# A change to a kernel

A Trainium2 kernel in Tile. Each change is traced through the code before it is run; then its result is given, and at the end why.

## The inputs

From the reference program:

~~~python
D_MODEL = 1024
BATCH = 1
SEQ = 1024
DEPTH = 1
MIX_WIDTH = D_MODEL
GDN_WIDTH = MIX_WIDTH // 2
GDN_HEAD_DIM = 64
GDN_HEADS = GDN_WIDTH // GDN_HEAD_DIM
GDN_CHUNK = 64
CONV_K = 5
SGU_WIDTH = MIX_WIDTH - GDN_WIDTH
SGU_GROUPS = 4
SGU_GROUP_DIM = SGU_WIDTH // SGU_GROUPS
SGU_CHUNK = 128
FF_DIM = 4 * D_MODEL
EPS = 1e-6
SPLIT_SIZES = (GDN_WIDTH, GDN_WIDTH, GDN_WIDTH, GDN_WIDTH,
               GDN_HEADS, GDN_HEADS, GDN_HEADS, GDN_HEADS,
               SGU_WIDTH, SGU_WIDTH)
SPLIT_POINTS = tuple(int(s) for s in np.cumsum(SPLIT_SIZES)[:-1])
IN_COLS = sum(SPLIT_SIZES)
kernel_name = "hybrid_gdn_sgu_encoder_block"
_first_inputs = setup_inputs
_narrow_inputs = setup_inputs
~~~

The reference program's inputs, by name, type and shape:

~~~text
x: float32 [1, 1024, 1024]
norm_mix: float32 [1, 1024]
w_in: float32 [1, 1024, 3104]
conv_w: float32 [1, 5, 1536]
a_log_fwd: float32 [1, 8]
dt_bias_fwd: float32 [1, 8]
a_log_bwd: float32 [1, 8]
dt_bias_bwd: float32 [1, 8]
gdn_norm: float32 [1, 64]
sgu_v_norm: float32 [1, 4, 128]
sgu_w: float32 [1, 4, 128, 128]
sgu_b: float32 [1, 4, 128]
sgu_out_norm: float32 [1, 4, 128]
w_out: float32 [1, 1024, 1024]
norm_ffn: float32 [1, 1024]
w_ff1: float32 [1, 1024, 4096]
w_ff2: float32 [1, 4096, 1024]
norm_final: float32 [1024]
~~~

## The kernel

This version passes the check below. Parts that the changes do not touch are left out, as marked.

~~~python
import math
from contextlib import ExitStack
import numpy as np
import concourse.bass as bass
import concourse.tile as tile
from concourse import mybir
from concourse._compat import with_exitstack
F32 = mybir.dt.float32
F32R = mybir.dt.float32r
I32 = mybir.dt.int32
AF = mybir.ActivationFunctionType
ALU = mybir.AluOpType
AX = mybir.AxisListType
PSUM = bass.MemoryType.PSUM
DRAM = bass.MemoryType.DRAM
P = 128
S = 1024
D = 1024
NT = D // P
NB = S // P
NH = 8
DH = 64
# ... lines 23 to 47 stand in the diff
        mm(ps, lh, rl, start=False, stop=False)
        mm(ps, ll, rh, start=False, stop=stop)
    def load_w(self, src, shape, raw_pool, w_pool, tag="w"):
        nc = self.nc
        raw = raw_pool.tile([P] + shape, F32, tag="raw", name="raw", bufs=2)
        nc.sync.dma_start(raw, src)
        w = w_pool.tile([P, 2] + shape, F32R, tag=tag, name="w", bufs={"w": 3, "wo": 2, "w1": 2, "w2": 5, "sguw": 1}[tag])
        nc.scalar.copy(w[:, 0], raw)
        lo = nc.gpsimd if tag in ("w", "sguw") else nc.vector
        lo.tensor_tensor(w[:, 1], raw, w[:, 0].bitcast(F32), ALU.subtract)
        return w
# ... lines 59 to 72 stand in the diff
        self.convw = sm[:, 8:68].rearrange("p (c t) -> p c t", t=5)
        self.sgub = sm[:, 68:72]
# ... lines 75 to 80 stand in the diff
        self.cg = cp.tile([P, 2, NPAIR, NB, 2], F32, name="cg")
        self.eg = cp.tile([P, 2, NPAIR, NB, 2], F32, name="eg")
        self.kd = cp.tile([P, 2, NPAIR, NB, 2], F32, name="kd")
# ... lines 84 to 171 stand in the diff
        ba = self.beta
        e = gp.tile(n, F32, name="ge")
        for r in range(2):
# ... lines 175 to 179 left out
        nc.scalar.activation(e, e, AF.Exp, scale=-1.0)
# ... lines 181 to 214 left out
        for r in range(2):
            h = slice(r * 64, r * 64 + 64)
            nc.scalar.activation(self.gl[h].rearrange("p q b t c -> p (q b t) c"),
                                 tot[h, r].rearrange("p c k -> p k c"), AF.Exp)
        pt = self.psg()
        nc.tensor.transpose(pt[:, :P], self.cg.rearrange("p r q b t -> p (r q b t)"), self.ident)
        row = gp.tile([P, 2, 64], F32, name="cgrow")
# ... lines 222 to 255 stand in the diff
            for b in range(4):
                nc.tensor.transpose(pt[:, b * P:(b + 1) * P], acc[:, (h * 4 + b) * P:(h * 4 + b + 1) * P], self.ident)
            if j == 2:
                nc.scalar.copy(tok[:, h * 4:h * 4 + 4].rearrange("p b c -> p (b c)"), pt)
            else:
# ... lines 261 to 286 stand in the diff
            rd = self.row_d[c, :, ps].rearrange("r k i -> r (k i)")
# ... lines 288 to 324 stand in the diff
        nc.vector.transpose(bl, bu.rearrange("p r u -> p (r u)"))
        nc.vector.scalar_tensor_tensor(X, X, -1.0, bl.unsqueeze(1).broadcast_to([P, 32, 32]), ALU.mult, ALU.mult)
        for k in range(30, 0, -1):
            m = 31 - k
            t = tkp.tile([P, 240], F32, tag="lt", name="lt", bufs=2)
            tv = t[:, :m * k].rearrange("p (c r) -> p c r", r=k)
# ... lines 331 to 342 stand in the diff
            for u in range(16):
                for q in (0, 2):
                    nc.tensor.matmul(py[q * 32 + 32:q * 32 + 64, u * 32:u * 32 + 32],
                                     n[q * 32:q * 32 + 32, g * 16 + u, 32:64], VT[q * 32:q * 32 + 32, g * 16 + u],
                                     start=True, stop=True)
# ... lines 348 to 353 stand in the diff
            qs = slice(q * 32, q * 32 + 32)
            q0 = slice(q * 32 - 32, q * 32)
            for u in range(16):
                nc.tensor.matmul(ph[q0, u * 32:u * 32 + 32], yt[qs, u], V[qs, u], start=True, stop=True)
# ... lines 358 to 450 stand in the diff
        self.gi += 1
        qk = gp.tile([P, 2, 2, DH], F32, tag="qk", name="qk")
        vke = gp.tile([P, 2, 3, DH], F32, tag="vke", name="vke")
# ... lines 454 to 462 left out
        n4 = [P, 2, 2, DH]
# ... lines 464 to 467 left out
        for c in range(2):
            h = slice(c * 64, c * 64 + 64)
            nc.gpsimd.tensor_tensor(Kr[h, :, :, c * 64:c * 64 + 64], qk[h, 1].unsqueeze(1).broadcast_to(m4),
                                    self.kd[h, :, p, b].unsqueeze(3).broadcast_to(m4), ALU.mult)
        gI = gp.tile([P, 4, DH], F32, tag="gI", name="gI")
# ... lines 473 to 478 stand in the diff
            for t in range(2):
                nc.tensor.matmul(pu[:, (r * 2 + t) * P:(r * 2 + t + 1) * P], Tr[:, r, t],
                                 vke[:, t, 0:2 + r:1 + r], start=True, stop=True)
        nc.scalar.copy(uw.rearrange("p r t i -> p (r t i)"), pu)
        for l, ps in ((Kr, pp), (Ar, pa)):
# ... lines 484 to 495 left out
        oa = st["oacc"][:, b].rearrange("p (t d) -> p t d", d=DH)
# ... lines 497 to 499 left out
        for t in range(2):
            nc.tensor.transpose(pt[:, t * P:(t + 1) * P], kw[:, t].rearrange("p r d -> p (r d)"), self.ident)
            nc.tensor.transpose(pt[:, 256 + t * P:384 + t * P], qe[:, t].rearrange("p r d -> p (r d)"), self.ident)
# ... lines 503 to 511 stand in the diff
        ch = lambda x, h, k: x[h, k // 2, k % 2]
        mt = lambda h, k, t: st["MT"][h, k // 2, t, (k % 2) * 64:(k % 2) * 64 + 64]
        nc.gpsimd.memset(s[F, 0], 0.0)
        nc.gpsimd.memset(s[B, NC - 1], 0.0)
        nc.vector.tensor_copy(s[F, 1], ch(st["Pst"], F, 0))
        nc.vector.tensor_copy(s[B, NC - 2], ch(st["Pst"], B, NC - 1))
        for k in range(1, NC - 1):
            j = NC - 1 - k
            pm = self.psg()
            for t in range(2):
                nc.tensor.matmul(pm[F, t * 64:t * 64 + 64], mt(F, k, t), s[F, k, t], start=True, stop=True)
                nc.tensor.matmul(pm[B, t * 64:t * 64 + 64], mt(B, j, t), s[B, j, t], start=True, stop=True)
# ... lines 524 to 531 stand in the diff
        for g in range(2):
            po = self.psg()
            for i in range(4):
                b = g * 4 + i
                for t in range(2):
                    for c in range(2):
                        nc.tensor.matmul(po[c * 64:c * 64 + 64, i * P + t * 64:i * P + t * 64 + 64],
                                         st["QT"][:, b, t, c * 64:c * 64 + 64], s[:, 2 * b + c, t],
# ... lines 540 to 558 stand in the diff
            for i in range(4):
# ... lines 560 to 572 stand in the diff
            for h in range(2):
                hs = slice(h * 512, h * 512 + 512)
                ps = self.psd()
                for i in range(len(cts)):
# ... lines 577 to 582 stand in the diff
            xp = self.pool("xf", 1, ctx, reuse_waits="tile")
            wp = self.pool("wf", 1, ctx, reuse_waits="tile")
# ... lines 585 to 598 stand in the diff
            for h in range(2):
                hs = slice(h * 512, h * 512 + 512)
                for dt in range(NT):
# ... lines 602 to 609 left out
            for c in range(NF // CH):
# ... lines 611 to 627 left out
                for n in range(2):
                    ns = slice(n * 512, n * 512 + 512)
                    w2 = [self.load_w(a["w2"][c * CH + i][:, ns], [512], wp, wp, tag="w2") for i in range(CH)]
                    for b in range(NB):
                        tb = slice(b * P, (b + 1) * P)
                        pf = ps2()
                        for i in range(CH):
                            self.mm3(pf, ff[i][:, 0, tb], ff[i][:, 1, tb], w2[i][:, 0], w2[i][:, 1], i == 0, i == CH - 1)
                        nc.vector.scalar_tensor_tensor(x1[b][:, ns], pf, r4[:, b:b + 1], x1[b][:, ns], ALU.mult,
# ... lines 637 to 646 stand in the diff
        dp = self.pool("scratch", 1, space=DRAM)
        self.z_d = dp.tile([NB, P, 512], F32, name="z_d")
        self.rs_d = dp.tile([S], F32, name="rs_d")
        self.row_d = dp.tile([2, 3, 64, 64], F32, name="row_d")
        self.tok_d = dp.tile([NPAIR, 3, P, NB * P], F32, name="tok_d")
        self.a_d = dp.tile([NPAIR, P, 32 * 64], F32, name="a_d")
# ... lines 653 to 664 stand in the diff
    Kern(tc, ctx, a, out).build()
def constants():
    i = np.arange(P)
    same = (i[:, None] // 64) == (i[None, :] // 64)
    f = np.float32
    j, k = i[:, None] % 64, np.arange(64)[None, :]
    pre = (same & (i[:, None] <= i[None, :])).astype(f)
    suf = (same & (i[:, None] >= i[None, :])).astype(f)
# ... lines 673 to 681 stand in the diff
    c = np.ascontiguousarray
    x = A["x"][0]
    w = A["w_in"][0]
# ... lines 685 to 688 left out
    r["wz"] = c(np.stack([dtile(w[:, 1536 + 272 * h:1808 + 272 * h], 2) for h in range(2)]))
    r["wqkv"] = c(np.stack([dtile(w[:, j * 512 + p * P:j * 512 + (p + 1) * P], 1)[0]
                            for p in range(NPAIR) for j in range(3)]))
    su, sv = w[:, 2080:2592], w[:, 2592:3104]
    r["ws"] = c(np.stack([dtile(np.concatenate([su[:, g * P:(g + 1) * P], sv[:, g * P:(g + 1) * P]], 1), 2)
                          for g in range(4)]))
    cw = A["conv_w"][0].reshape(5, 3, NPAIR, P).transpose(3, 2, 1, 0).reshape(P, 60)
    og = A["sgu_out_norm"][0].T
    r["small"] = c(np.concatenate([
        A["norm_mix"][0].reshape(NT, P).T, cw, A["sgu_b"][0].T, A["norm_ffn"][0].reshape(NT, P).T, og,
        np.tile(A["gdn_norm"][0], 2)[:, None]], 1))
# ... lines 700 to 721 left out
~~~

## The check

Each version is built for the chip and then run in the instruction-level simulator with its race detector on. The run must end, and the outputs must be finite and agree with the reference within bounds. A version can fail by a data race, a semaphore race, a deadlock, NaN or inf, wrong values, a read of memory that it has not written, or a refusal by the build. The simulator fills memory that was never written with NaN and refuses most reads of bytes that still belong to an earlier tile. Tile gives a tile its slot at its first write; tiles of one tag take their slots in the order in which the code first writes them, while other ready work may be reordered; a deadlock over slots is found when the kernel is built.

## Change 1, to the kernel above

~~~diff
--- before.py
+++ after.py
@@ -23,25 +23,41 @@
 NPAIR = NH // 2
 NF = 32
 EPS = 1e-6
-NEG = -3.0e38
 DBG = {}
 class Kern:
     def __init__(self, tc, ctx, a, out):
         self.tc, self.nc, self.ctx, self.a, self.out = tc, tc.nc, ctx, a, out
+        self.lanes, self.credit = {}, 0.0
+    def side(self, lane, *gens):
+        self.lanes.setdefault(lane, []).extend(gens)
+    def pump(self):
+        while self.credit > 0 and any(self.lanes.values()):
+            for q in list(self.lanes.values()):
+                while q:
+                    try:
+                        self.credit -= next(q[0])
+                        break
+                    except StopIteration:
+                        q.pop(0)
+        if not any(self.lanes.values()):
+            self.credit = min(self.credit, 0.0)
+    def weave(self, main):
+        for t in main:
+            self.credit += t
+            self.pump()
+    def drain(self):
+        while any(self.lanes.values()):
+            self.credit = 1.0
+            self.pump()
     def pool(self, name, bufs=1, ctx=None, **kw):
         return (ctx or self.ctx).enter_context(self.tc.tile_pool(name=name, bufs=bufs, **kw))
     def dbg(self, name, ap):
         if name in DBG:
             self.nc.sync.dma_start(DBG[name], ap)
-    def rsqrt(self, out, in_, scale, tmp, mul=1.0):
-        v = self.nc.vector
-        v.tensor_scalar(in_, in_, scale, EPS, ALU.mult, ALU.add)
-        v.tensor_scalar(out.bitcast(I32), in_.bitcast(I32), -0.5, 1597463007.0, ALU.mult, ALU.add)
-        for k in range(3):
-            m = mul if k == 2 else 1.0
-            v.tensor_tensor(tmp, out, out, ALU.mult)
-            v.scalar_tensor_tensor(tmp, tmp, -0.5 * m, in_, ALU.mult, ALU.mult)
-            v.scalar_tensor_tensor(out, tmp, 1.5 * m, out, ALU.add, ALU.mult)
+    def rsqrt(self, out, in_, scale=1.0, mul=1.0):
+        nc = self.nc
+        nc.gpsimd.tensor_scalar(in_, in_, scale / mul ** 2, EPS / mul ** 2, ALU.mult, ALU.add)
+        nc.gpsimd.tensor_tensor(out, in_, self.mhalf.broadcast_to(list(out.shape)), ALU.pow)
     def mm3(self, ps, lh, ll, rh, rl, start, stop):
         mm = self.nc.tensor.matmul
         mm(ps, lh, rh, start=start, stop=False)
@@ -59,14 +75,13 @@
     def consts(self):
         nc, a = self.nc, self.a
         cp = self.cp = self.pool("const")
-        c = cp.tile([P, 128 * 5 + 64 * 4], F32, name="cst")
+        c = cp.tile([P, 128 * 5 + 64 * 3], F32, name="cst")
         nc.sync.dma_start(c, a["cst"])
         self.ident = c[:, 0:128]
         self.tri = [c[:, 128:256], c[:, 256:384]]
         self.half = [c[:, 384:512], c[:, 512:640]]
-        self.mask_n = c[:, 640:704]
-        self.mask_a = c[:, 704:832].rearrange("p (r i) -> p r i", i=64)
-        self.i64 = c[:, 832:896]
+        self.mask_a = c[:, 640:768].rearrange("p (r i) -> p r i", i=64)
+        self.i64 = c[:, 768:832]
         sm = cp.tile([P, 8 + 60 + 4 + 8 + 4 + 1], F32, name="smallc")
         nc.sync.dma_start(sm, a["small"])
         self.nmix = sm[:, 0:8]
@@ -75,6 +90,8 @@
         self.nffn = sm[:, 72:80]
         self.ogain = sm[:, 80:84]
         self.gdng = sm[:, 84:85]
+        self.mhalf = cp.tile([P, 1], F32, name="mhalf")
+        nc.vector.memset(self.mhalf, -0.5)
         gr = cp.tile([P, 2, 16], F32, name="gater")
         nc.sync.dma_start(gr, a["gatep"].partition_broadcast(P))
         self.alog, self.dtb = gr[:, 0], gr[:, 1]
@@ -84,88 +101,109 @@
         self.gl = cp.tile([P, NPAIR, NB, 2, 2], F32, name="gl")
         self.beta = cp.tile([P, 2, NPAIR, NB, 2], F32, name="beta")
         self.rstd = cp.tile([P, NB], F32, name="rstd")
-    def phase1(self):
-        nc, tc, a = self.nc, self.tc, self.a
-        with ExitStack() as ctx:
-            xp = self.pool("xg", 1, ctx)
-            rawp = self.pool("rawp", 2, ctx)
-            wp = self.pool("wp", 3, ctx)
-            gp = self.pool("gatesp", 1, ctx)
-            ps = self.pool("ps1", 4, ctx, space=PSUM)
-            zctx = ExitStack()
-            zp = self.pool("zp", 1, zctx)
-            self.psd = lambda: ps.tile([P, 512], F32, tag="d", name="psd")
-            self.psg = lambda: ps.tile([P, 512], F32, tag="g", name="psg")
-            xh, xl = [], []
-            def load_x(dt):
-                raw = rawp.tile([P, S], F32, tag="raw", name="xraw")
-                nc.sync.dma_start(raw, a["xT"][dt])
-                h = xp.tile([P, S], F32R, name=f"xh{dt}")
-                l = xp.tile([P, S], F32R, name=f"xl{dt}")
-                g = self.nmix[:, dt:dt + 1]
-                nc.scalar.activation(h, raw, AF.Copy, scale=g)
-                nc.vector.scalar_tensor_tensor(l, raw, g, h.bitcast(F32), ALU.mult, ALU.subtract)
-                xh.append(h)
-                xl.append(l)
-            self.gp1 = gp
-            gt = zp.tile([P, NB, 32], F32, name="gt")
-            acc = [self.psd() for _ in range(4)] + [self.psg() for _ in range(4)]
-            zw = {}
-            for dt in range(NT):
-                if dt % 4 == 0:
-                    zw[1, dt // 4] = self.load_w(a["wz"][1, dt // 4], [4, 272], rawp, wp)
-                load_x(dt)
-                w = zw[1, dt // 4]
-                for b in range(NB):
-                    tb = slice(b * P, (b + 1) * P)
-                    self.mm3(acc[b][:, :272], xh[dt][:, tb], xl[dt][:, tb], w[:, 0, dt % 4], w[:, 1, dt % 4],
-                             dt == 0, dt == NT - 1)
-            zraw = zp.tile([P, NB, 272], F32, name="zraw")
+    def load_x(self, dt, xp, rawp):
+        nc = self.nc
+        raw = rawp.tile([P, S], F32, tag="raw", name="xraw")
+        nc.sync.dma_start(raw, self.a["xT"][dt])
+        h = xp.tile([P, S], F32R, name=f"xh{dt}")
+        l = xp.tile([P, S], F32R, name=f"xl{dt}")
+        g = self.nmix[:, dt:dt + 1]
+        nc.scalar.activation(h, raw, AF.Copy, scale=g)
+        nc.vector.scalar_tensor_tensor(l, raw, g, h.bitcast(F32), ALU.mult, ALU.subtract)
+        self.xh.append(h)
+        self.xl.append(l)
+    def tok_mm(self, ps, b, w, dts):
+        tb = slice(b * P, (b + 1) * P)
+        for dt in dts:
+            wd = w[dt // 4]
+            self.mm3(ps, self.xh[dt][:, tb], self.xl[dt][:, tb], wd[:, 0, dt % 4], wd[:, 1, dt % 4],
+                     dt == 0, dt == NT - 1)
+    def z_gates(self, xp, gp, zp):
+        nc, a, rawp, wp = self.nc, self.a, self.rawp, self.wp
+        gt = zp.tile([P, NB, 32], F32, name="gt")
+        acc = [self.psd() for _ in range(3)] + [self.psg() for _ in range(5)]
+        w1 = []
+        for dt in range(NT):
+            if dt % 4 == 0:
+                w1.append(self.load_w(a["wz"][1, dt // 4], [4, 272], rawp, wp))
+            self.load_x(dt, xp, rawp)
             for b in range(NB):
-                (nc.vector.tensor_copy if b % 2 else nc.scalar.copy)(zraw[:, b], acc[b][:, :272])
+                self.tok_mm(acc[b][:, :272], b, w1, [dt])
+        zraw = zp.tile([P, NB, 272], F32, name="zraw")
+        for b in range(NB):
+            (nc.vector.tensor_copy if b % 2 else nc.scalar.copy)(zraw[:, b], acc[b][:, :272])
+        w0 = [self.load_w(a["wz"][0, h], [4, 272], rawp, wp) for h in range(2)]
+        ss = zp.tile([P, NB], F32, name="ss")
+        for b in range(NB):
+            xr = rawp.tile([P, D], F32, tag="raw", name="xtok")
+            nc.sync.dma_start(xr, a["x"][b])
+            nc.scalar.activation(xr, xr, AF.Square, accum_out=ss[:, b:b + 1])
+        pz = {}
+        for b in range(2):
+            pz[b] = self.psd()
+            self.tok_mm(pz[b][:, :272], b, w0, range(NT))
+        self.rsqrt(self.rstd, ss, 1.0 / D)
+        rst = self.psg()
+        nc.tensor.transpose(rst[:NB, :P], self.rstd, self.ident)
+        rsr = zp.tile([NB, P], F32, name="rsr")
+        nc.vector.tensor_copy(rsr, rst[:NB, :P])
+        nc.sync.dma_start(self.rs_d.rearrange("(b t) -> b t", t=P), rsr)
+        self.rrow = gp.tile([P, S], F32, name="rrow")
+        nc.sync.dma_start(self.rrow, self.rs_d.partition_broadcast(P))
+        nc.vector.tensor_tensor(gt, zraw[:, :, 240:272], self.rstd.unsqueeze(2).broadcast_to([P, NB, 32]), ALU.mult)
+        for b in range(NB):
+            zt = zp.tile([P, 272], F32, tag="zt", name="zt", bufs=3)
+            nc.scalar.activation(zt, pz.pop(b)[:, :272], AF.Silu, scale=self.rstd[:, b:b + 1])
+            nc.sync.dma_start(self.z_d[b][:, 0:272], zt)
+            nc.scalar.activation(zraw[:, b, :240], zraw[:, b, :240], AF.Silu, scale=self.rstd[:, b:b + 1])
+            nc.sync.dma_start(self.z_d[b][:, 272:512], zraw[:, b, :240])
+            if b + 2 < NB:
+                pz[b + 2] = self.psd()
+                self.tok_mm(pz[b + 2][:, :272], b + 2, w0, range(NT))
+        self.gates(gt, zp)
+    def project(self):
+        nc = self.nc
+        late = []
+        for p in range(NPAIR):
+            cm = self.tkp.tile([P, 2, S], F32, tag="cm", name="cm")
+            for j in range(3):
+                w = self.load_w(self.a["wqkv"][p * 3 + j], [NT, P], self.rawp, self.wp)
+                x = self.cvp.tile([P, S + 4], F32, tag="cx", name="cx")
+                nc.gpsimd.memset(x[:, 0:2], 0.0)
+                nc.gpsimd.memset(x[:, S + 2:S + 4], 0.0)
+                for h in range(2):
+                    ps = self.psd()
+                    th = slice(h * 512, h * 512 + 512)
+                    for dt in range(NT):
+                        self.mm3(ps, w[:, 0, dt], w[:, 1, dt], self.xh[dt][:, th], self.xl[dt][:, th],
+                                 dt == 0, dt == NT - 1)
+                    late.append((self.evac_qkv, ps, x, h, p, j, cm))
+                    if len(late) > 1:
+                        f, *args = late.pop(0)
+                        f(*args)
+                    yield 5.2
+            w = [self.load_w(self.a["ws"][p, h], [4, 256], self.rawp, self.wp) for h in range(2)]
             for h in range(2):
-                zw[0, h] = self.load_w(a["wz"][0, h], [4, 272], rawp, wp)
-            ss = gp.tile([P, 2, NB], F32, name="ss")
-            for b in range(NB):
-                xr = rawp.tile([P, D], F32, tag="raw", name="xtok")
-                nc.sync.dma_start(xr, a["x"][b])
-                nc.scalar.activation(xr, xr, AF.Square, accum_out=ss[:, 0, b:b + 1])
-            self.rsqrt(self.rstd, ss[:, 0], 1.0 / D, ss[:, 1])
-            rst = self.psg()
-            nc.tensor.transpose(rst[:NB, :P], self.rstd, self.ident)
-            rsr = gp.tile([NB, P], F32, name="rsr")
-            nc.vector.tensor_copy(rsr, rst[:NB, :P])
-            nc.sync.dma_start(self.rs_d.rearrange("(b t) -> b t", t=P), rsr)
-            self.rrow = gp.tile([P, S], F32, name="rrow")
-            nc.sync.dma_start(self.rrow, self.rs_d.partition_broadcast(P))
-            nc.vector.tensor_tensor(gt, zraw[:, :, 240:272], self.rstd.unsqueeze(2).broadcast_to([P, NB, 32]),
-                                    ALU.mult)
-            for b in range(NB):
-                tb = slice(b * P, (b + 1) * P)
-                nc.scalar.activation(zraw[:, b, :240], zraw[:, b, :240], AF.Silu, scale=self.rstd[:, b:b + 1])
-                nc.sync.dma_start(self.z_d[b][:, 272:512], zraw[:, b, :240])
-                pz = self.psd()
-                for dt in range(NT):
-                    w = zw[0, dt // 4]
-                    self.mm3(pz[:, :272], xh[dt][:, tb], xl[dt][:, tb], w[:, 0, dt % 4], w[:, 1, dt % 4],
-                             dt == 0, dt == NT - 1)
-                zt = zp.tile([P, 272], F32, tag="zt", name="zt", bufs=3)
-                nc.scalar.activation(zt, pz[:, :272], AF.Silu, scale=self.rstd[:, b:b + 1])
-                nc.sync.dma_start(self.z_d[b][:, 0:272], zt)
-            self.gates(gt, zp)
-            zctx.close()
-            self.cvp = self.pool("cvp", 1, ctx, reuse_waits="tile")
-            self.tkp = self.pool("tkp", 1, ctx, reuse_waits="tile")
-            self.sgup = self.pool("sgup", 1, ctx, reuse_waits="tile")
-            self.sgu_init(rawp)
-            self.tbd = self.tkp.tile([P, 2 * NB * 2, 64], F32, name="tbd")
-            nc.gpsimd.memset(self.tbd, 0.0)
-            for p in range(NPAIR):
-                cm = self.tkp.tile([P, 2, S], F32, tag="cm", name="cm")
-                for j in range(3):
-                    self.qkv(p, j, xh, xl, rawp, wp, cm)
-                self.stage1(p, cm)
-                self.sgu(p, xh, xl, rawp, wp)
+                uv = self.sgup.tile([P, 4, 256], F32, tag="uv", name="uv", bufs=2)
+                for i in range(4):
+                    ps = self.psd()
+                    self.tok_mm(ps[:, :256], h * 4 + i, w, range(NT))
+                    late.append((self.evac_sgu, ps, uv, i, p, h))
+                    f, *args = late.pop(0)
+                    f(*args)
+                    yield 2.6
+        for f, *args in late:
+            f(*args)
+    def evac_qkv(self, ps, x, h, p, j, cm):
+        self.nc.vector.tensor_tensor(x[:, 2 + h * 512:514 + h * 512], ps, self.rrow[:, h * 512:h * 512 + 512],
+                                     ALU.mult)
+        if h == 1:
+            self.side("conv", self.conv(p, j, x, cm))
+    def evac_sgu(self, ps, uv, i, g, h):
+        b = h * 4 + i
+        self.nc.scalar.activation(uv[:, i], ps[:, :256], AF.Gelu, scale=self.rstd[:, b:b + 1])
+        if i == 3:
+            self.side("sgu", self.sgu(g, h, uv))
     def gates(self, gt, gp):
         nc = self.nc
         n = [P, NB, 16]
@@ -222,34 +260,26 @@
         nc.vector.tensor_copy(row, pt[:, :P].rearrange("p (c i) -> p c i", c=2))
         neg = gp.tile([P, 2, 64], F32, name="cgneg")
         nc.vector.tensor_scalar(neg[64:128], row[64:128], -1.0, None, ALU.mult)
-        self.ncg = self.gp1.tile([P, 2, NPAIR, NB, 2], F32, name="ncg")
+        self.ncg = self.cp.tile([P, 2, NPAIR, NB, 2], F32, name="ncg")
         nc.vector.tensor_copy(self.ncg[:, 0], self.cg[:, 0])
         nc.vector.tensor_scalar(self.ncg[:, 1], self.cg[:, 1], -1.0, None, ALU.mult)
         for c in range(2):
             for k, src in enumerate((row[0:64], neg[64:128], row[64:128])):
                 nc.sync.dma_start(self.row_d[c, k], src[:, c])
-    def qkv(self, p, j, xh, xl, rawp, wp, cm):
-        nc = self.nc
-        ct = p * 3 + j
-        w = self.load_w(self.a["wqkv"][ct], [NT, P], rawp, wp)
-        x = self.cvp.tile([P, S + 4], F32, tag="cx", name="cx")
-        nc.gpsimd.memset(x[:, 0:2], 0.0)
-        nc.gpsimd.memset(x[:, S + 2:S + 4], 0.0)
-        for h in range(2):
-            ps = self.psd()
-            th = slice(h * 512, h * 512 + 512)
-            for dt in range(NT):
-                self.mm3(ps, w[:, 0, dt], w[:, 1, dt], xh[dt][:, th], xl[dt][:, th], dt == 0, dt == NT - 1)
-            nc.vector.tensor_tensor(x[:, 2 + h * 512:514 + h * 512], ps, self.rrow[:, th], ALU.mult)
+    def conv(self, p, j, x, cm):
+        nc = self.nc
         acc = self.cvp.tile([P, S], F32, tag="ca", name="ca", bufs=2)
-        cw = self.convw[:, ct]
+        cw = self.convw[:, p * 3 + j]
         nc.scalar.activation(acc, x[:, 0:S], AF.Copy, scale=cw[:, 0:1])
         for t in range(1, 5):
             nc.vector.scalar_tensor_tensor(acc, x[:, t:t + S], cw[:, t:t + 1], acc, ALU.mult, ALU.add)
+            yield 1.3
         nc.scalar.activation(acc, acc, AF.Silu)
-        tok = self.tkp.tile([P, NB, P], F32, tag="tok", name="tok", bufs=3)
+        yield 0.5
+        tok = self.tkp.tile([P, NB, P], F32, tag="tok", name="tok", bufs=2)
         pts = []
-        n = self.cvp.tile([P, 3, 16], F32, tag="nrm", name="nrm", bufs=2)
+        if j < 2:
+            n = self.cvp.tile([P, 2, 16], F32, tag="nrm", name="nrm", bufs=2)
         for h in range(2):
             pt = self.psg()
             pts.append(pt)
@@ -261,26 +291,29 @@
                 sq = self.cvp.tile([P, 512], F32, tag="sq", name="sq")
                 nc.scalar.activation(sq, pt, AF.Square)
                 nc.vector.tensor_reduce(n[:, 0, h * 8:h * 8 + 8], sq.rearrange("p (k d) -> p k d", d=DH), AX.X, ALU.add)
+            yield 0.7
         if j < 2:
-            self.rsqrt(n[:, 1], n[:, 0], 1.0, n[:, 2], DH ** -0.5 if j == 0 else 1.0)
+            self.rsqrt(n[:, 1], n[:, 0], mul=DH ** -0.5 if j == 0 else 1.0)
+            yield 2.0
             for h in range(2):
                 tv = tok[:, h * 4:h * 4 + 4].rearrange("p b (t d) -> p (b t) d", d=DH)
                 nc.vector.tensor_tensor(tv, pts[h].rearrange("p (k d) -> p k d", d=DH),
                                         n[:, 1, h * 8:h * 8 + 8].unsqueeze(2).broadcast_to([P, 8, DH]), ALU.mult)
+            yield 1.2
         nc.sync.dma_start(self.tok_d[p, j], tok.rearrange("p b c -> p (b c)"))
         if j == 2:
+            self.side("chunk", self.stage1(p, cm))
             return
         for h in range(2):
             pt = self.psg()
             for b in range(4):
                 nc.tensor.transpose(pt[:, b * P:(b + 1) * P], tok[:, h * 4 + b], self.ident)
             nc.scalar.copy(cm[:, j, h * 512:h * 512 + 512], pt)
-    def stage1(self, p, cm):
-        nc = self.nc
-        tkp = self.tkp
-        U = 32
-        n = tkp.tile([P, U, 64], F32, tag="n", name="n")
-        A = tkp.tile([P, U, 64], F32, tag="A", name="A")
+            yield 0.5
+    def prep(self, p):
+        nc, tkp = self.nc, self.tkp
+        n = tkp.tile([P, 32, 64], F32, tag="n", name="n")
+        A = tkp.tile([P, 32, 64], F32, tag="A", name="A")
         ps = slice(p * 16, p * 16 + 16)
         for c in range(2):
             h = slice(c * 64, c * 64 + 64)
@@ -288,37 +321,45 @@
             nc.sync.dma_start(n[h].rearrange("p (r u) i -> p r (u i)", r=2), rd[0:2].partition_broadcast(64))
             nc.sync.dma_start(A[h, 16:32].rearrange("p u i -> p (u i)"), rd[2].partition_broadcast(64))
         b16 = lambda x: x.rearrange("p b t -> p (b t)").unsqueeze(2).broadcast_to([P, 16, 64])
-        bm = lambda m, k: m.unsqueeze(1).broadcast_to([P, k, 64])
-        for v, part in ((n[:, 0:16], self.ncg[:, 0, p]), (n[:, 16:32], self.ncg[:, 1, p]),
-                        (A[:, 16:32], self.cg[:, 1, p])):
+        bm = lambda m: m.unsqueeze(1).broadcast_to([P, 16, 64])
+        for v, part, m in ((n[:, 0:16], self.ncg[:, 0, p], 0), (n[:, 16:32], self.ncg[:, 1, p], 0),
+                           (A[:, 16:32], self.cg[:, 1, p], 1)):
             nc.gpsimd.tensor_tensor(v, v, b16(part), ALU.subtract)
-        nc.vector.tensor_tensor(n, n, bm(self.mask_a[:, 0], U), ALU.min)
-        nc.vector.tensor_tensor(A[:, 16:32], A[:, 16:32], bm(self.mask_a[:, 1], 16), ALU.min)
-        nc.scalar.activation(n, n, AF.Exp)
-        nc.scalar.activation(A[:, 16:32], A[:, 16:32], AF.Exp)
+            nc.scalar.activation(v, v, AF.Abs)
+            nc.scalar.activation(v, v, AF.Exp, scale=-1.0)
+            nc.gpsimd.tensor_tensor(v, v, bm(self.mask_a[:, m]), ALU.mult)
+        self.nA = n, A
+    def stage1(self, p, cm):
+        nc, tkp = self.nc, self.tkp
+        U = 32
+        n, A = self.nA
         n5 = n.rearrange("p (r b t) i -> p r b t i", r=2, b=NB)
         A5 = A.rearrange("p (r b t) i -> p r b t i", r=2, b=NB)
         for hh in range(2):
             pk, pq = self.psg(), self.psg()
-            for b in range(NB):
-                for c in range(2):
-                    ch = slice(b * P + c * 64, b * P + c * 64 + 64)
-                    kq = cm[hh * 64:hh * 64 + 64]
-                    o = slice(b * 64, b * 64 + 64)
-                    nc.tensor.matmul(pk[c * 64:c * 64 + 64, o], kq[:, 1, ch], kq[:, 1, ch], start=True, stop=True)
-                    nc.tensor.matmul(pq[c * 64:c * 64 + 64, o], kq[:, 1, ch], kq[:, 0, ch], start=True, stop=True)
+            for ps, w in ((pq, 0), (pk, 1)):
+                for b in range(NB):
+                    for c in range(2):
+                        ch = slice(b * P + c * 64, b * P + c * 64 + 64)
+                        kq = cm[hh * 64:hh * 64 + 64]
+                        nc.tensor.matmul(ps[c * 64:c * 64 + 64, b * 64:b * 64 + 64], kq[:, 1, ch], kq[:, w, ch],
+                                         start=True, stop=True)
+            yield 1.0
             pk = pk.rearrange("p (b i) -> p b i", i=64)
             pq = pq.rearrange("p (b i) -> p b i", i=64)
             nc.vector.tensor_tensor(A5[:, 0, :, hh], pq, n5[:, 0, :, hh], ALU.mult)
             nc.vector.tensor_tensor(A5[:, 1, :, hh], pq, A5[:, 1, :, hh], ALU.mult)
+            yield 1.2
             for r in range(2):
                 nc.vector.tensor_tensor(n5[:, r, :, hh], pk, n5[:, r, :, hh], ALU.mult)
+            yield 1.2
         nc.sync.dma_start(self.a_d[p], A.rearrange("p u i -> p (u i)"))
         X = tkp.tile([P, 32, 32], F32, tag="lane", name="lane")
         for q in range(4):
             qs = slice(q * 32, q * 32 + 32)
             o = 32 * (q % 2)
             nc.vector.transpose(X[qs], n[qs, :, o:o + 32].rearrange("p u j -> p j u"))
+            yield 1.1
         bl = tkp.tile([P, 32], F32, tag="bl", name="bl")
         bu = tkp.tile([P, 2, 16], F32, tag="bu", name="bu")
         nc.vector.tensor_copy(bu, self.beta[:, :, p].rearrange("p r b t -> p r (b t)"))
@@ -331,12 +372,15 @@
             nc.vector.tensor_tensor(tv, X[:, k:k + 1, 0:k].broadcast_to([P, m, k]),
                                     X[:, k + 1:32, k:k + 1].broadcast_to([P, m, k]), ALU.mult)
             nc.vector.tensor_tensor(X[:, k + 1:32, 0:k], X[:, k + 1:32, 0:k], tv, ALU.add)
+            yield 0.6
         nc.vector.memset(X.rearrange("p c r -> p (c r)")[:, 0:1024:33], 1.0)
         nc.vector.tensor_tensor(X, X, bl.unsqueeze(2).broadcast_to([P, 32, 32]), ALU.mult)
         V = tkp.tile([P, U, 32], F32, tag="V", name="V")
         VT = tkp.tile([P, U, 32], F32, tag="VT", name="VT")
         nc.vector.transpose(V.rearrange("p u c -> p c u"), X)
+        yield 2.2
         nc.vector.transpose(VT.rearrange("p u r -> p r u"), X.rearrange("p c r -> p r c"))
+        yield 2.0
         yt = tkp.tile([P, U, 32], F32, tag="lane", name="yt")
         for g in range(2):
             py = self.psg()
@@ -348,6 +392,7 @@
             for q in (1, 3):
                 nc.scalar.copy(yt[q * 32:q * 32 + 32, g * 16:g * 16 + 16].rearrange("p u r -> p (u r)"),
                                py[q * 32:q * 32 + 32])
+            yield 1.5
         T = self.tbd
         ph = self.psg()
         for q in (1, 3):
@@ -358,93 +403,74 @@
                 nc.tensor.matmul(ph[qs, u * 32:u * 32 + 32], V[qs, 16 + u], yt[qs, 16 + u], start=True, stop=True)
             for s_, r, o in ((q0, 0, 32), (qs, 1, 0)):
                 nc.scalar.mul(T[s_, r * 16:r * 16 + 16, o:o + 32], ph[s_].rearrange("p (u j) -> p u j", j=32), -1.0)
+        yield 1.5
         for q in range(4):
             qs = slice(q * 32, q * 32 + 32)
             o = 32 * (q % 2)
             nc.scalar.copy(T[qs, 0:16, o:o + 32], V[qs, 0:16])
             nc.gpsimd.tensor_copy(T[qs, 16:32, o:o + 32], VT[qs, 16:32])
         nc.sync.dma_start(self.t_d[p], T.rearrange("p u i -> p (u i)"))
-    def sgu_init(self, rawp):
+        if p + 1 < NPAIR:
+            self.prep(p + 1)
+        yield 0.5
+    def sgu_init(self):
         nc, sp = self.nc, self.sgup
         self.sgv = sp.tile([P, 512], F32, name="sgv")
         nc.sync.dma_start(self.sgv, self.a["sgug"].partition_broadcast(P))
-        self.sgw = self.load_w(self.a["sguw"], [4, P], rawp, sp, tag="sguw")
-    def sgu(self, g, xh, xl, rawp, wp):
-        nc, a, sp = self.nc, self.a, self.sgup
+        self.sgw = self.load_w(self.a["sguw"], [4, P], self.rawp, sp, tag="sguw")
+    def sgu(self, g, h, uv):
+        nc, sp = self.nc, self.sgup
         gv, ws = self.sgv, self.sgw
-        if True:
-            w = [self.load_w(a["ws"][g, h], [4, 256], rawp, wp) for h in range(2)]
-            for h in range(2):
-                uv = sp.tile([P, 4, 256], F32, tag="uv", name="uv", bufs=2)
-                for i in range(4):
-                    b = h * 4 + i
-                    tb = slice(b * P, (b + 1) * P)
-                    pu = self.psd()
-                    for dt in range(NT):
-                        wd = w[dt // 4]
-                        self.mm3(pu[:, :256], xh[dt][:, tb], xl[dt][:, tb], wd[:, 0, dt % 4], wd[:, 1, dt % 4],
-                                 dt == 0, dt == NT - 1)
-                    nc.scalar.activation(uv[:, i], pu[:, :256], AF.Gelu, scale=self.rstd[:, b:b + 1])
-                u, v = uv[:, :, 0:P], uv[:, :, P:2 * P]
-                n4 = [P, 4, P]
-                sq = sp.tile(n4, F32, tag="ssq", name="ssq")
-                nc.scalar.activation(sq, v, AF.Square)
-                n = sp.tile([P, 4], F32, tag="sn", name="sn", bufs=2)
-                ns = sp.tile([P, 2, 4], F32, tag="sns", name="sns", bufs=2)
-                nc.vector.tensor_reduce(ns[:, 0], sq, AX.X, ALU.add)
-                self.rsqrt(n, ns[:, 0], 1.0 / P, ns[:, 1])
-                nc.vector.tensor_tensor(v, v, n.unsqueeze(2).broadcast_to(n4), ALU.mult)
-                vs = sp.tile([P, 2, 4, P], F32R, tag="vs", name="vs")
-                nc.scalar.copy(vs[:, 0], v)
-                nc.gpsimd.tensor_tensor(vs[:, 1], v, vs[:, 0].bitcast(F32), ALU.subtract)
-                pm = self.psg()
-                self.mm3(pm, ws[:, 0, g], ws[:, 1, g], vs[:, 0].rearrange("p b c -> p (b c)"),
-                         vs[:, 1].rearrange("p b c -> p (b c)"), True, True)
-                m = sp.tile(n4, F32, tag="sm", name="sm", bufs=2)
-                pmv = pm.rearrange("p (b c) -> p b c", c=P)
-                nc.vector.tensor_tensor(m, pmv, gv[:, g * P:g * P + P].unsqueeze(1).broadcast_to(n4), ALU.mult)
-                nc.vector.scalar_tensor_tensor(m, m, self.sgub[:, g:g + 1], u, ALU.add, ALU.mult)
-                nc.scalar.activation(sq, m, AF.Square)
-                n = sp.tile([P, 4], F32, tag="sn", name="sn", bufs=2)
-                ns = sp.tile([P, 2, 4], F32, tag="sns", name="sns", bufs=2)
-                nc.vector.tensor_reduce(ns[:, 0], sq, AX.X, ALU.add)
-                self.rsqrt(n, ns[:, 0], 1.0 / P, ns[:, 1])
-                nc.gpsimd.tensor_tensor(m, m, n.unsqueeze(2).broadcast_to(n4), ALU.mult)
-                nc.sync.dma_start(self.sg_d[h * 4:h * 4 + 4, :, g].rearrange("b t c -> t b c"), m)
-    def phase2(self):
-        nc, tc, a = self.nc, self.tc, self.a
-        with ExitStack() as ctx:
-            op = self.pool("outp", 1, ctx, reuse_waits="tile")
-            sp = self.pool("scanp", 2, ctx, reuse_waits="tile")
-            gp = self.pool("groupp", 3, ctx, reuse_waits="tile")
-            ps = self.pool("ps2", 1, ctx, space=PSUM)
-            self.psd = lambda: ps.tile([P, 512], F32, tag="d", name="psd", bufs=2)
-            self.psg = lambda: ps.tile([P, 512], F32, tag="g", name="psg", bufs=6)
-            x1 = self.x1
-            for b in range(NB):
-                nc.sync.dma_start(x1[b], a["x"][b])
-            self.ring = []
-            for nm in ("Tr", "Ar", "Kr"):
-                self.ring.append([gp.tile([P, 2, 2, P], F32, name=f"{nm}{i}", bufs=1) for i in range(3)])
-                for t in self.ring[-1]:
-                    nc.gpsimd.memset(t, 0.0)
-            self.gi = 0
-            mixa = []
-            for p in range(NPAIR):
-                st = {}
-                st["MT"] = sp.tile([P, NB, 2, P], F32, tag="MT", name="MT")
-                st["Pst"] = sp.tile([P, NB, 2, 2, DH], F32, tag="Pst", name="Pst")
-                st["QT"] = sp.tile([P, NB, 2, P], F32, tag="QT", name="QT")
-                st["oacc"] = sp.tile([P, NB, P], F32, tag="oacc", name="oacc")
-                for b in (0, 7, 1, 6, 2, 5, 3, 4):
-                    self.group(p, b, st, gp)
-                self.scan(p, st, sp)
-                if p < 2:
-                    mb = [self.mix_b(2 * p + i, op) for i in range(2)]
-                    self.outproj([4 + 2 * p, 5 + 2 * p], mb, op)
-                mixa.append(self.o_out(p, st, sp, op))
-                if p % 2:
-                    self.outproj([p - 1, p], mixa[p - 1:p + 1], op)
+        u, v = uv[:, :, 0:P], uv[:, :, P:2 * P]
+        n4 = [P, 4, P]
+        sq = sp.tile(n4, F32, tag="ssq", name="ssq")
+        nc.scalar.activation(sq, v, AF.Square)
+        n = sp.tile([P, 2, 4], F32, tag="sn", name="sn", bufs=2)
+        nc.vector.tensor_reduce(n[:, 0], sq, AX.X, ALU.add)
+        yield 0.7
+        self.rsqrt(n[:, 1], n[:, 0], 1.0 / P)
+        yield 2.0
+        nc.gpsimd.tensor_tensor(v, v, n[:, 1].unsqueeze(2).broadcast_to(n4), ALU.mult)
+        vs = sp.tile([P, 2, 4, P], F32R, tag="vs", name="vs")
+        nc.scalar.copy(vs[:, 0], v)
+        nc.gpsimd.tensor_tensor(vs[:, 1], v, vs[:, 0].bitcast(F32), ALU.subtract)
+        yield 1.5
+        pm = self.psg()
+        self.mm3(pm, ws[:, 0, g], ws[:, 1, g], vs[:, 0].rearrange("p b c -> p (b c)"),
+                 vs[:, 1].rearrange("p b c -> p (b c)"), True, True)
+        m = sp.tile(n4, F32, tag="sm", name="sm", bufs=2)
+        pmv = pm.rearrange("p (b c) -> p b c", c=P)
+        nc.vector.tensor_tensor(m, pmv, gv[:, g * P:g * P + P].unsqueeze(1).broadcast_to(n4), ALU.mult)
+        yield 0.7
+        nc.vector.scalar_tensor_tensor(m, m, self.sgub[:, g:g + 1], u, ALU.add, ALU.mult)
+        yield 0.7
+        sq = sp.tile(n4, F32, tag="ssq", name="ssq")
+        nc.scalar.activation(sq, m, AF.Square)
+        n = sp.tile([P, 2, 4], F32, tag="sn", name="sn", bufs=2)
+        nc.vector.tensor_reduce(n[:, 0], sq, AX.X, ALU.add)
+        yield 0.7
+        self.rsqrt(n[:, 1], n[:, 0], 1.0 / P)
+        yield 2.0
+        nc.gpsimd.tensor_tensor(m, m, n[:, 1].unsqueeze(2).broadcast_to(n4), ALU.mult)
+        nc.sync.dma_start(self.sg_d[h * 4:h * 4 + 4, :, g].rearrange("b t c -> t b c"), m)
+    def groups(self, p):
+        sp = self.scanp
+        st = self.st[p] = {}
+        st["MT"] = sp.tile([P, NB, 2, P], F32, tag="MT", name="MT")
+        st["Pst"] = sp.tile([P, NB, 2, 2, DH], F32, tag="Pst", name="Pst")
+        st["QT"] = sp.tile([P, NB, 2, P], F32, tag="QT", name="QT")
+        st["oacc"] = sp.tile([P, NB, P], F32, tag="oacc", name="oacc")
+        prev = None
+        for b in (0, 7, 1, 6, 2, 5, 3, 4):
+            g = self.group(p, b, st, self.groupp)
+            next(g)
+            if prev:
+                for _ in prev:
+                    pass
+            prev = g
+            yield 3.0
+        for _ in prev:
+            pass
     def group(self, p, b, st, gp):
         nc = self.nc
         Tr, Ar, Kr = (x[self.gi % len(x)] for x in self.ring)
@@ -473,6 +499,7 @@
         nc.gpsimd.tensor_tensor(gI, self.i64.unsqueeze(1).broadcast_to([P, 4, 64]),
                                 self.gl[:, p, b].rearrange("p t c -> p (t c)").unsqueeze(2).broadcast_to([P, 4, 64]),
                                 ALU.mult)
+        yield
         uw = gp.tile([P, 2, 2, P], F32, tag="uw", name="uw")
         pu, pa, pp = self.psg(), self.psg(), self.psg()
         for r in range(2):
@@ -503,9 +530,10 @@
         nc.vector.tensor_tensor(st["MT"][:, b].rearrange("p t i -> p (t i)"), gI.rearrange("p k d -> p (k d)"),
                                 pt[:, 0:256], ALU.subtract)
         nc.scalar.copy(st["QT"][:, b].rearrange("p t i -> p (t i)"), pt[:, 256:512])
-    def scan(self, p, st, sp):
+    def scan(self, p):
         nc = self.nc
         NC = 2 * NB
+        sp, st = self.scanp, self.st[p]
         s = sp.tile([P, NC, 2, DH], F32, tag="S", name="S", bufs=1)
         st["S"] = s
         F, B = slice(0, 64), slice(64, 128)
@@ -524,8 +552,10 @@
             pv = pm[:, 0:128].rearrange("p (t d) -> p t d", t=2)
             nc.vector.tensor_tensor(s[F, k + 1], pv[F], ch(st["Pst"], F, k), ALU.add)
             nc.vector.tensor_tensor(s[B, j - 1], pv[B], ch(st["Pst"], B, j), ALU.add)
-    def o_out(self, p, st, sp, op):
-        nc = self.nc
+            yield 1.5
+    def o_out(self, p):
+        nc = self.nc
+        sp, st = self.scanp, self.st[p]
         s, oa = st["S"], st["oacc"]
         z = sp.tile([P, NB, P], F32, tag="zp", name="zp", bufs=1)
         nc.sync.dma_start(z, self.z_d[:, :, p * P:(p + 1) * P].rearrange("b t c -> t b c"))
@@ -540,19 +570,23 @@
                                          start=True, stop=True)
             ov = oa[:, g * 4:g * 4 + 4].rearrange("p b c -> p (b c)")
             nc.vector.tensor_tensor(ov, ov, po, ALU.add)
-        sq = op.tile([P, NB * P], F32, tag="tmp", name="osq", bufs=2)
+            yield 1.5
+        sq = sp.tile([P, NB * P], F32, tag="osq", name="osq", bufs=1)
         of = oa.rearrange("p b c -> p (b c)")
         nc.scalar.activation(sq, of, AF.Square)
-        n = sp.tile([P, 3, 16], F32, tag="on", name="on", bufs=1)
+        n = sp.tile([P, 2, 16], F32, tag="on", name="on", bufs=1)
         k64 = lambda x: x.rearrange("p (k d) -> p k d", d=DH)
         nc.vector.tensor_reduce(n[:, 0], k64(sq), AX.X, ALU.add)
-        self.rsqrt(n[:, 1], n[:, 0], 1.0 / DH, n[:, 2])
+        yield 1.2
+        self.rsqrt(n[:, 1], n[:, 0], 1.0 / DH)
+        yield 2.0
         nc.vector.tensor_tensor(k64(of), k64(of), n[:, 1].unsqueeze(2).broadcast_to([P, 16, DH]), ALU.mult)
         nc.vector.tensor_tensor(oa, oa, z, ALU.mult)
-        return self.to_cm(oa, self.gdng, op)
-    def to_cm(self, t, gain, op):
-        nc = self.nc
-        m = op.tile([P, 2, S], F32R, tag="mix", name="mix", bufs=3)
+        yield 2.4
+        yield from self.to_cm(oa, self.gdng, "A", p)
+    def to_cm(self, t, gain, *key):
+        nc = self.nc
+        m = self.mix[key] = self.outp.tile([P, 2, S], F32R, tag="mix", name="mix", bufs=4)
         for h in range(2):
             pt = self.psg()
             hs = slice(h * 512, h * 512 + 512)
@@ -560,13 +594,14 @@
                 nc.tensor.transpose(pt[:, i * P:i * P + P], t[:, h * 4 + i], self.ident)
             nc.scalar.activation(m[:, 0, hs], pt, AF.Copy, scale=gain)
             nc.vector.scalar_tensor_tensor(m[:, 1, hs], pt, gain, m[:, 0, hs].bitcast(F32), ALU.mult, ALU.subtract)
-        return m
-    def mix_b(self, g, op):
-        t = op.tile([P, NB, P], F32, tag="tmp", name="sgt", bufs=2)
+            yield 1.0
+    def mix_b(self, g):
+        t = self.outp.tile([P, NB, P], F32, tag="tmp", name="sgt", bufs=2)
         self.nc.sync.dma_start(t, self.sg_d[:, :, g].rearrange("b t c -> t b c"))
-        return self.to_cm(t, self.ogain[:, g:g + 1], op)
-    def outproj(self, cts, mix, op):
-        nc = self.nc
+        yield from self.to_cm(t, self.ogain[:, g:g + 1], "B", g)
+    def outproj(self, cts, keys):
+        nc, op = self.nc, self.outp
+        mix = [self.mix[k] for k in keys]
         w = [self.load_w(self.a["wo"][ct], [D], op, op, tag="wo") for ct in cts]
         for b in range(NB):
             tb = slice(b * P, (b + 1) * P)
@@ -577,6 +612,7 @@
                     self.mm3(ps, mix[i][:, 0, tb], mix[i][:, 1, tb], w[i][:, 0, hs], w[i][:, 1, hs],
                              i == 0, i == len(cts) - 1)
                 nc.vector.tensor_tensor(self.x1[b][:, hs], ps, self.x1[b][:, hs], ALU.add)
+                yield 1.3
     def phase3(self):
         nc, a, x1 = self.nc, self.a, self.x1
         with ExitStack() as ctx:
@@ -585,14 +621,14 @@
             ps = self.pool("ps3", 1, ctx, space=PSUM)
             ps1 = lambda: ps.tile([P, 512], F32, tag="f1", name="psf1", bufs=4)
             ps2 = lambda: ps.tile([P, 512], F32, tag="f2", name="psf2", bufs=4)
-            ss = xp.tile([P, 3, NB], F32, name="ss2")
+            ss = xp.tile([P, 2, NB], F32, name="ss2")
             r4 = xp.tile([P, NB], F32, name="r4")
             scr = lambda: wp.tile([P, D], F32, tag="scr", name="scr", bufs=1)
             for h in range(2):
                 bs = slice(h * 4, h * 4 + 4)
                 for b in range(h * 4, h * 4 + 4):
                     nc.scalar.activation(scr(), x1[b], AF.Square, accum_out=ss[:, 0, b:b + 1])
-                self.rsqrt(ss[:, 1, bs], ss[:, 0, bs], 1.0 / D, ss[:, 2, bs])
+                self.rsqrt(ss[:, 1, bs], ss[:, 0, bs], 1.0 / D)
                 nc.vector.tensor_tensor(r4[:, bs], ss[:, 1, bs], ss[:, 1, bs], ALU.mult)
             xh = [xp.tile([P, S], F32R, name=f"fh{dt}") for dt in range(NT)]
             xl = [xp.tile([P, S], F32R, name=f"fl{dt}") for dt in range(NT)]
@@ -637,10 +673,10 @@
                                                        ALU.add)
             nf = wp.tile([P, D], F32, tag="nf", name="nf", bufs=1)
             nc.sync.dma_start(nf, a["nfin"].partition_broadcast(P))
-            fs = xp.tile([P, 3, NB], F32, name="fs")
+            fs = xp.tile([P, 2, NB], F32, name="fs")
             for b in range(NB):
                 nc.scalar.activation(scr(), x1[b], AF.Square, accum_out=fs[:, 0, b:b + 1])
-                self.rsqrt(fs[:, 1, b:b + 1], fs[:, 0, b:b + 1], 1.0 / D, fs[:, 2, b:b + 1])
+                self.rsqrt(fs[:, 1, b:b + 1], fs[:, 0, b:b + 1], 1.0 / D)
                 nc.vector.scalar_tensor_tensor(x1[b], x1[b], fs[:, 1, b:b + 1], nf, ALU.mult, ALU.mult)
                 nc.sync.dma_start(self.out[b], x1[b])
     def scratch(self):
@@ -653,12 +689,71 @@
         self.t_d = dp.tile([NPAIR, P, 32 * 64], F32, name="t_d")
         self.sg_d = dp.tile([NB, P, 4, P], F32, name="sg_d")
     def build(self):
+        nc, a = self.nc, self.a
         self.scratch()
         self.consts()
-        self.phase1()
+        pctx, left, right, zctx = ExitStack(), ExitStack(), ExitStack(), ExitStack()
+        ps = self.pool("ps", 1, pctx, space=PSUM)
+        self.psd = lambda: ps.tile([P, 512], F32, tag="d", name="psd", bufs=3)
+        self.psg = lambda: ps.tile([P, 512], F32, tag="g", name="psg", bufs=5)
+        R = dict(side="right", reuse_waits="tile")
+        xp = self.pool("xg", 1, right, **R)
+        gp = self.gp1 = self.pool("gatesp", 1, right, **R)
+        self.rawp = self.pool("rawp", 2, right, **R)
+        self.wp = self.pool("wp", 3, right, **R)
+        zp = self.pool("zp", 1, zctx)
+        self.xh, self.xl = [], []
+        self.z_gates(xp, gp, zp)
+        zctx.close()
+        self.cvp = self.pool("cvp", 1, left, reuse_waits="tile")
+        self.tkp = self.pool("tkp", 1, left, reuse_waits="tile")
+        self.sgup = self.pool("sgup", 1, left, reuse_waits="tile")
+        self.sgu_init()
+        self.tbd = self.tkp.tile([P, 32, 64], F32, name="tbd")
+        nc.gpsimd.memset(self.tbd, 0.0)
+        self.prep(0)
+        self.weave(self.project())
+        right.close()
+        right = ExitStack()
+        self.st, self.mix = {}, {}
+        self.groupp = gp = self.pool("groupp", 2, right, **R)
+        self.scanp = self.pool("scanp", 2, right, **R)
+        self.ring, self.gi = [], 0
+        for nm, k in (("Tr", 3), ("Ar", 3), ("Kr", 2)):
+            self.ring.append([gp.tile([P, 2, 2, P], F32, name=f"{nm}{i}", bufs=1) for i in range(k)])
+            for t in self.ring[-1]:
+                nc.gpsimd.memset(t, 0.0)
+        self.weave(self.groups(0))
+        self.drain()
+        left.close()
+        left = ExitStack()
         xp = self.pool("x1p", 1, reuse_waits="tile")
         self.x1 = [xp.tile([P, D], F32, name=f"x1_{b}") for b in range(NB)]
-        self.phase2()
+        for b in range(NB):
+            nc.sync.dma_start(self.x1[b], a["x"][b])
+        self.outp = self.pool("outp", 1, left, reuse_waits="tile")
+        self.side("scan", self.scan(0))
+        self.side("mix", self.mix_b(0), self.mix_b(1))
+        self.weave(self.groups(1))
+        self.drain()
+        self.side("scan", self.o_out(0), self.scan(1))
+        self.weave(self.outproj([4, 5], [("B", 0), ("B", 1)]))
+        self.weave(self.groups(2))
+        self.drain()
+        self.side("scan", self.o_out(1), self.scan(2))
+        self.weave(self.groups(3))
+        self.drain()
+        self.side("scan", self.o_out(2), self.scan(3))
+        self.side("mix", self.mix_b(2), self.mix_b(3))
+        self.weave(self.outproj([0, 1], [("A", 0), ("A", 1)]))
+        self.drain()
+        self.side("scan", self.o_out(3))
+        self.weave(self.outproj([6, 7], [("B", 2), ("B", 3)]))
+        self.drain()
+        self.weave(self.outproj([2, 3], [("A", 2), ("A", 3)]))
+        right.close()
+        left.close()
+        pctx.close()
         self.phase3()
 @with_exitstack
 def block_kernel(ctx, tc, a, out):
@@ -673,9 +768,7 @@
     h0 = np.repeat((i[:, None] < 64).astype(f), P, 1)
     return np.ascontiguousarray(np.concatenate([
         np.eye(P, dtype=f), pre, suf, h0, 1 - h0,
-        np.where(j < k, 0, NEG).astype(f),
-        np.where(j <= k, 0, NEG).astype(f),
-        np.where(j >= k, 0, NEG).astype(f),
+        (j <= k).astype(f), (j >= k).astype(f),
         (j == k).astype(f)], 1))
 def layouts(i):
     A = {k: np.asarray(v) for k, v in i.items()}
~~~

### Trace

1. The hunks, in order.
- Helpers `side`, `pump`, `weave`, `drain` interleave generators at trace time. `rsqrt` moves to GpSimd with `ALU.pow` against `mhalf`.
- `cst` shrinks to 832 columns; `mask_n` goes; `mhalf` [P,1] is added.
- `phase1` splits into `z_gates`, `project`, `evac_qkv`, `evac_sgu`; PSUM tags are "d" (3) and "g" (5); evacuation runs one step behind through `late`.
- `ncg` moves to `cp`. `conv` is a generator; "tok" has 2 slots; "cx" and "cm" name no `bufs` in pools of 1.
- `prep` builds `n`, `A` with Abs, Exp and a 0/1 mask. `stage1` yields and calls `prep(p + 1)`.
- `sgu`, `groups`, `scan`, `o_out`, `to_cm` ("mix" 4 slots), `mix_b`, `outproj` become generators.
- `phase3` drops the rsqrt scratch. `build` places pools left and right and weaves the phases. The masks become 0/1.

2. Constants and `rsqrt`. 5·128 + 3·64 = 832; `mask_a` is 640:768, `i64` is 768:832, and `constants()` concatenates five 128-wide and three 64-wide blocks in that order. `(ss·scale/mul² + EPS/mul²)^-0.5` equals `mul·(ss·scale + EPS)^-0.5`, the old value. All operands (`ss`, `n`, `rstd`, `fs`, `mhalf`) are SBUF, legal for GpSimd, and `consts` memsets `mhalf` first. On `pow` for GpSimd the Trainium skill does not say.

3. `prep`. Where the mask was 0 the difference of cumulative log decays is at most 0, so exp(-|v|) equals exp(min(v,0)); elsewhere the factor 0 replaces exp(NEG). |v| is finite, so no inf arises. `A[:, 0:16]` is written in `stage1` before the `a_d` DMA. `prep(p + 1)` stands after the last read of `n` (the `py` matmuls), so the single "n" and "A" slots are free in trace order.

4. PSUM in `z_gates`. 3 + 5 = 8 banks. `acc` takes all eight, and the `zraw` copies release them before `pz[0]`, `pz[1]` and `rst`. `pz.pop(b)` is read before `pz[b + 2]` is written, so at most three "d" tiles are live. The "w" tag has 3 slots: `w1[0]`, `w1[1]`, `w0[0]` fill them, and `w0[1]` waits on matmuls traced earlier. This function is sound.

5. The `late` queue in `project`, p = 0, j = 0. h = 0 appends, length 1, no call. h = 1 appends and pops `evac_qkv(h=0)`, writing `x0[:, 2:514]`. At the `yield 5.2` no lane has work, so credit is clamped to 0. `evac_qkv(h=1)` for `x0` is still queued.

6. j = 1 begins: `x = self.cvp.tile([P, S + 4], F32, tag="cx", name="cx")`, then `nc.gpsimd.memset(x[:, 0:2], 0.0)`. Pool `cvp` is made with `bufs` 1 and this call names none, so "cx" has one slot. The memset is the first write of `x1` and needs that slot. `x0` is released only after `evac_qkv(h=1)` and the five reads in `conv(0,0)`, all traced after this memset. Is that a cycle, or only a reordering?

7. What releasing `x0` needs. The "d" tiles: `ps(0,0)`, `ps(0,1)`, `ps(1,0)` fit three slots. The matmuls of j = 1, h = 0 do not touch `x1`. `evac_qkv` for `x0` h = 1 needs `ps(0,1)` and `rrow`; `conv(0,0)` needs a "ca" slot (2, both free). The four taps run on VectorE. In the pump after j = 1, h = 0 the credit 5.2 covers four yields of 1.3, so all taps of `x0` are traced before the evacuation into `x1`. Nothing in that chain depends on `x1` or on a GpSimd result. Other ready work may pass the waiting memset, so `x0` is released. No cycle at this trip; the slot wait is only a stall.

8. Later trips of "cx". At j = 1, h = 1 credit 5.2 (residue about 0) pays Silu 0.5, two transposes 0.7 each, rsqrt 2.0, scaling 1.2, total 5.1, then one more 0.5. At j = 2, `x2`'s memset waits on `x1`; `conv(0,1)` is queued behind the tail of `conv(0,0)` and needs "ca", "g", none of which waits on `x2`. With the lanes "chunk" and "sgu" sharing credit later, `conv` falls behind, and the evacuations into a newer `x` are traced before the older taps. Those evacuations hold "d" slots while blocked, but taps, Silu and transposes use "ca" and "g", not "d". The chain still drains.

9. The "cm" slot. `cm` for p + 1 is first written at the end of `conv(p+1, 0)` by `nc.scalar.copy(cm[:, j, ...], pt)`. It needs `cm(p)` released, after the hh = 1 matmuls of `stage1(p)`. `conv(p,2)` is queued at the first SGU step (i = 0 pops the last `evac_qkv`). Each pump round advances every lane one step. `stage1(p)` is queued when `conv(p,2)` ends; its hh = 1 matmuls are its step 4, while the `cm` write is step 10 of the next conv. For this to hold `stage1(p-1)` must be finished. `stage1` costs 6.8 + 4.4 + 18 + 4.2 + 3 + 2 = 38.4 credit in 47 steps; conv costs about 11.3 + 11.3 + 7.1 = 29.7 in 30 steps; two `sgu` cost 16.6. That is about 85 per pair, against 6·5.2 + 8·2.6 = 52 supplied. The lanes "conv" and "chunk" lag.

10. Follow the lag. The lanes advance by equal step counts, conv needs about 30 steps per pair and chunk 47. `stage1(0)` starts with `conv(1,0)` at round 0 and ends at round 47. `conv(1,2)` ends near round 30 and queues `stage1(1)`, which starts only at round 47. `conv(2,0)` writes `cm(2)` near round 40, before `stage1(1)` has read `cm(1)`. Its two `pt` tiles take "g" slots and stay blocked; `conv(2,1)` then takes two more for `pts`, which release after scaling into "tok" if a slot is free. "tok" of `conv(2,0)` releases after its transposes, so one is.

11. The "g" count. "g" tiles are first written in trace order. After round 40: two blocked (`conv(2,0)`). `stage1(0)`'s `py`, `py`, `ph` pass through. `stage1(1)` hh = 0 takes `pq`, `pk` at round 48 (conv(2,1) step 7, `pts` 2 tiles): these can release. Around rounds 50 to 51 `conv(2,1)` writes two more `pt` into `cm(2)`, also blocked: four held. `stage1(1)` hh = 1 comes at round 51 and needs `pq` and `pk`. With `pq` fully written first, read by the two `A5` multiplies and released, `pk` can reuse the fifth slot. The `A5` multiply reads `n5` before the `pk` update, in that order. One slot suffices, provided no fifth blocked tile precedes. `conv(2,2)` tiles come later and release through "tok". The margin is one slot, and the round counts depend on credit timing that shifts the start of `conv(2,0)` later, which helps.

12. Remaining places. "uv" (2 slots) waits on `sgu`, which needs "g", not "d". `groups(0)` reads `t_d[0]`, `a_d[0]`, traced long before. `zip`-free ring indexing gives Kr `gi % 2`, with at most two groups open. "mix": B0, B1, A0, A1, then A2, B2, B3 are traced while `outproj([0,1])` reads A0, A1; B0, B1 are released, so A0, A1, B2, B3 fill four slots and A2's blocked `pt` tiles hold "g", while `outproj` uses "d" and releases A0. `scan(p+1)` follows `o_out(p)` in one lane, freeing "S". SBUF totals cannot be formed from the printed lines.

13. Weighing. No printed line gives a certain fault. The riskiest access is the write of `cm(p+1)` holding "g" banks while `stage1(p)` is pending; the loop `for ps, w in ((pq, 0), (pk, 1))` lets hh = 1 proceed on one free bank. A slot deadlock is the leading alternative, then a space refusal. The forecast is a pass, narrowly.

Verdict before the run: it passes the check (chance of passing: 42 in 100).

### Result

The version passed the check.

## Why change 1 passed

A near version deadlocked:

~~~text
DeadlockException: Deadlock detected!
Tile S_6575 (needed by I-6576, InstMemset from kernel.py::542) is waiting for a slot of tag 'S' (without tag= or offset=, a tile's tag is its name) of pool 'scanp' (bufs=1); all of that tag's slots are held by S_6229.
Tile zp_6975 (needed by I-6976, InstDMACopy from kernel.py::561) is waiting for a slot of tag 'zp' (without tag= or offset=, a tile's tag is its name) of pool 'scanp' (bufs=1); all of that tag's slots are held by zp_6850.
Tile w_7094 (needed by I-7095, InstTensorCopy from kernel.py::71) is waiting for a slot of tag 'wo' of pool 'outp' (bufs=2); all of that tag's slots are held by w_6834, w_6839.
[cut]
~~~

From that version to this one:

~~~diff
--- before.py
+++ after.py
@@ -587,5 +587,5 @@
     def to_cm(self, t, gain, *key):
         nc = self.nc
-        m = self.mix[key] = self.outp.tile([P, 2, S], F32R, tag="mix", name="mix", bufs=3)
+        m = self.mix[key] = self.outp.tile([P, 2, S], F32R, tag="mix", name="mix", bufs=4)
         for h in range(2):
             pt = self.psg()
@@ -734,6 +734,5 @@
         self.outp = self.pool("outp", 1, left, reuse_waits="tile")
         self.side("scan", self.scan(0))
-        self.side("mix", self.mix_b(0))
-        self.side("mix", self.mix_b(1))
+        self.side("mix", self.mix_b(0), self.mix_b(1))
         self.weave(self.groups(1))
         self.drain()
@@ -745,10 +744,9 @@
         self.weave(self.groups(3))
         self.drain()
-        self.side("scan", self.scan(3))
+        self.side("scan", self.o_out(2), self.scan(3))
+        self.side("mix", self.mix_b(2), self.mix_b(3))
         self.weave(self.outproj([0, 1], [("A", 0), ("A", 1)]))
-        self.side("mix", self.mix_b(2))
-        self.side("mix", self.mix_b(3))
         self.drain()
-        self.side("scan", self.o_out(2), self.o_out(3))
+        self.side("scan", self.o_out(3))
         self.weave(self.outproj([6, 7], [("B", 2), ("B", 3)]))
         self.drain()
~~~

The place on which the near version turns is tag "S": `s = sp.tile([P, NC, 2, DH], F32, tag="S", name="S", bufs=1)`. `scan(p)` writes it, and the `po` matmuls of `o_out(p)` read it last. The line `self.side("scan", self.o_out(2), self.scan(3))` puts both in one lane, so those reads are traced before the next scan's memset.

The near version traced `self.scan(3)` first and `self.o_out(2)` a phase later. The message shows S_6575, needed by an InstMemset, waiting for the slot that S_6229 holds. These are the tiles of `scan(3)` and `scan(2)`: no other scan is traced ahead of the `o_out` that frees its slot.

The rule comes from the check's account of Tile, not from a skill page: tiles of one tag are first written in code order. `scan(3)` takes 14 `pm` tiles of tag "g", each first written by a matmul that reads the new `s`. The `po` tiles of `o_out(2)` are also "g" and come after them, so the old `s` is never released.

The other waits likely follow from this. zp_6975 is likely `o_out(3)` behind the stalled `o_out(2)`. w_7094 is likely `outproj([2, 3], ...)` behind `outproj([6, 7], ...)`, whose inputs also need "g".

The diff also raises "mix" from 3 slots to 4; the printed part of the message names no "mix" tile, and no run shown tests that line alone. The build found the deadlock, so no program resulted. The pass settles nothing about GpSimd `ALU.pow` on the chip (not run).

The trace in hindsight. Step 12 closed the risk the near version hit: "`scan(p+1)` follows `o_out(p)`". Step 13 ranked `cm` above it.
- Step 7, "Nothing ... depends ... on a GpSimd result": `x0`'s pads and `rstd` come from GpSimd, traced earlier.
- Step 8, "pays Silu 0.5": subtracting 1.3 four times from 5.2 in floating point leaves a small positive credit, so Silu is traced in the pump before; the end of this pump is the same.
- Step 9, "47 steps": `stage1` has 46. "30 steps": conv has 11 + 11 + 7 = 29.
- Step 10, "starts with `conv(1,0)` at round 0": `stage1(0)` starts seven `project` yields before `conv(1,0)` is queued.

Step 11's one-slot margin rests on those rounds and is a guess. Step 3's sign claim and step 12's `t_d[0]`, `a_d[0]` reads rest on left-out lines. The pass settles slots and SBUF space, and `pow` in the simulator only.

To carry over. When a change interleaves generators in Tile, check for each `bufs=1` tag that the old tile's last reader is traced before the new tile's first write. If it is not, check whether that reader needs a tile of another tag, such as a PSUM tag, ordered behind work that waits on the new tile.
